# A change to a kernel

A Trainium2 kernel in raw Bass. Each change is traced through the code before it is run; then its result is given, and at the end why.

## The inputs

From the reference program:

~~~python
D_MODEL = 1024
BATCH = 1
SEQ = 256
DEPTH = 2
DEC_BATCH = 1
DEC_SEQ = 256
PAST_LEN = 128
CHUNK = 128
A_GROUPS = 8
A_WIDTH = D_MODEL
A_GROUP_DIM = A_WIDTH // A_GROUPS
B_HEADS = 8
B_HEAD_DIM = D_MODEL // (2 * B_HEADS)
B_WIDTH = B_HEADS * 2 * B_HEAD_DIM
Q_BLOCK = 128
ATTN_SCALE = B_HEAD_DIM ** -0.5
N_BUCKETS = 32
MAX_DIST = 128
D_FF = 2816
CONV_W = 3
EPS = 1e-6
SPLITS = (A_WIDTH, 2 * A_WIDTH, 2 * A_WIDTH + B_WIDTH, 2 * A_WIDTH + 2 * B_WIDTH,
          2 * A_WIDTH + 3 * B_WIDTH, 2 * A_WIDTH + 3 * B_WIDTH + D_MODEL)
IN_COLS = 2 * A_WIDTH + 3 * B_WIDTH + 2 * D_MODEL
kernel_name = "hybrid_sgu_diffattn_encoder"
_drawn_inputs = setup_inputs
def setup_inputs(seed: int = 0) -> dict:
    key = jax.random.key(seed)
    ks = jax.random.split(key, 20)
    f32 = jnp.float32
    nrm = lambda k, shape, scale: jax.random.normal(k, shape, f32) * scale
    return {
        "x_prompt": nrm(ks[0], (BATCH, SEQ, D_MODEL), 1.0),
        "x_sample": nrm(ks[1], (DEC_BATCH, DEC_SEQ, D_MODEL), 1.0),
        "rel_bias": nrm(ks[2], (N_BUCKETS, B_HEADS), 0.5),
        "g_mix": 1.0 + nrm(ks[3], (DEPTH, D_MODEL), 0.02),
        "w_in": nrm(ks[4], (DEPTH, D_MODEL, IN_COLS), D_MODEL ** -0.5),
        "sgu_g": 1.0 + nrm(ks[5], (DEPTH, A_WIDTH), 0.02),
        "sgu_w": nrm(ks[6], (DEPTH, A_GROUPS, CHUNK, CHUNK), 0.5 * CHUNK ** -0.5),
        "sgu_b": 1.0 + nrm(ks[7], (DEPTH, A_GROUPS, CHUNK), 0.1),
        "lam_qk": nrm(ks[8], (DEPTH, 4, B_HEAD_DIM), 0.1),
        "sub_g": 1.0 + nrm(ks[9], (DEPTH, 2 * B_HEAD_DIM), 0.02),
        "w_br": nrm(ks[10], (DEPTH, 2, A_WIDTH, D_MODEL), A_WIDTH ** -0.5),
        "w_out": nrm(ks[11], (DEPTH, D_MODEL, D_MODEL), D_MODEL ** -0.5),
        "g_ffn": 1.0 + nrm(ks[12], (DEPTH, D_MODEL), 0.02),
        "w_up": nrm(ks[13], (DEPTH, D_MODEL, 2 * D_FF), D_MODEL ** -0.5),
        "conv_w": nrm(ks[14], (DEPTH, CONV_W, 2 * D_FF), CONV_W ** -0.5),
        "conv_b": nrm(ks[15], (DEPTH, 2 * D_FF), 0.02),
        "w_down": nrm(ks[16], (DEPTH, D_FF, D_MODEL), D_FF ** -0.5),
        "g_final": 1.0 + nrm(ks[17], (D_MODEL,), 0.02),
    }
def setup_inputs(seed=0):
    import zlib
    import numpy as np
    out = dict(_drawn_inputs(seed))
    spreads = {}
    factors = {'sgu_g': 8.0, 'sub_g': 5.281, 'g_ffn': 3.088, 'conv_b': 2.908, 'g_final': 2.869}
    for name, (base, spread) in spreads.items():
        noise = np.random.default_rng([zlib.crc32(name.encode()), seed]).standard_normal(out[name].shape)
        drawn = base * np.exp(spread * noise) if base else spread * noise
        out[name] = __import__('jax').numpy.asarray(drawn.astype(out[name].dtype))
    for name, factor in factors.items():
        out[name] = (out[name] * factor).astype(out[name].dtype)
    return out
~~~

## The kernel

This version passes the check below. Parts that the changes do not touch are left out, as marked.

~~~python
import math
import numpy as np
import concourse.bass as bass
from concourse import mybir
F32 = mybir.dt.float32
F32R = mybir.dt.float32r
ALU = mybir.AluOpType
ACT = mybir.ActivationFunctionType
AX = mybir.AxisListType
LN_EXP = "natural_log_exp_and_others"
P = 128
D_MODEL = 1024
KT = D_MODEL // P
SEQ = 256
REQS = 2
N = REQS * SEQ
# ... lines 17 to 20 left out
D_FF = 2816
FT = D_FF // P
# ... lines 23 to 27 left out
CW = 256
PAIRS = D_MODEL // CW
FSLOT = D_FF // CW
# ... lines 31 to 37 left out
S_O = S_M2 + 2 * PAIRS
S_F = S_O + PAIRS
S_D = S_F + 2 * FSLOT
SLOTS = S_D + 3 * PAIRS
NS = 8
S_S = S_F + NS
SZ = S_D - S_S
PLAIN = SLOTS - SZ
HALVES = 2 * PLAIN
UNITS = 4 * HEADS
assert SLOTS % 2 == 0 and NS % 2 == 0
def nth(s):
    assert s < S_S or s >= S_D
    return s if s < S_S else s - SZ
# ... lines 52 to 67 left out
def bucket_onehot():
    f = np.float32
    half = N_BUCKETS // 2
    exact = half // 2
    rel = np.arange(-(SEQ - 1), SEQ)
# ... lines 73 to 77 left out
def encoder_kernel(nc, x_prompt, x_sample, rel_bias, g_mix, w_in, sgu_g, sgu_w, sgu_b, lam_qk, sub_g,
# ... lines 79 to 82 left out
    bias_rows = nc.dram_tensor("bias_rows", [HEADS, 2 * SEQ], F32, kind="Internal")
# ... lines 84 to 125 left out
    x_res = sb("x_res", 135, [P, KT, N])
    u_t = sb("u_t", 151, [P, KT, N])
    bias_t = sb("bias_t", 167, [P, HEADS, 3 * P])
    logit = [sb(f"logit{i}", 179 + 2 * i, [P, 2, SEQ]) for i in range(2)]
    attn = [sb(f"attn{i}", 183 + i, [P, SEQ]) for i in range(2)]
    attn_t = [sb(f"attn_t{i}", 185 + 2 * i, [P, 2, SEQ]) for i in range(2)]
# ... lines 132 to 155 left out
    conv = [sb(f"conv{i}", 195 + 2 * i, [P, REQS, SEQ]) for i in range(2)]
    act = [sb(f"act{i}", 131 + 2 * i, [P, REQS, SEQ]) for i in range(2)]
    g_f32 = sb("g_f32", 151, [P, FT, N])
    h = [sb(f"h{j}", kb, [P, 4, N]) for j, kb in enumerate((159, 183))]
    h_t = sb("h_t", 167, [P, 4, 4, SEQ])
    h_low = sb("h_low", 135, [P, KT, N], F32R)
    h_set = sb("h_set", 87, [P, 11, 4, SEQ], F32R)
    s234 = [sb(f"s234_{i}", kb, [P, 12, P]) for i, kb in enumerate((66, 60, 167))]
    m5 = [sb(f"m5_{i}", 72 + i, [P, SEQ]) for i in range(2)]
# ... lines 165 to 176 left out
    buckets = sb("buckets", 157, [N_BUCKETS, 2 * SEQ - 1])
# ... lines 178 to 180 left out
    bias_v = sb("bias_v", 187, [HEADS, 2 * SEQ])
# ... lines 182 to 206 left out
    log_ok, rms_ok = sem("log_ok"), sem("rms_ok")
# ... lines 208 to 226 left out
    conv1_ok, conv0_ok, conv2_ok = sem("conv1_ok"), sem("conv0_ok"), sem("conv2_ok")
    rms_p_ok, h_ok, h_t_ok = sem("rms_p_ok"), sem("h_ok"), sem("h_t_ok")
    h_hi_ok, h_lo_vector, h_lo_pool = sem("h_hi_ok"), sem("h_lo_vector"), sem("h_lo_pool")
    staged, s_add, s_hi, s_lo, s1_low = sem("staged"), sem("s_add"), sem("s_hi"), sem("s_lo"), sem("s1_low")
    block_done, seeded, block_sum = sem("block_done"), sem("seeded"), sem("block_sum")
    spilled2, reloaded2 = sem("spilled2"), sem("reloaded2")
    act_ok, gated_ok, g_hi_ok, g_lo_ok = sem("act_ok"), sem("gated_ok"), sem("g_hi_ok"), sem("g_lo_ok")
    x_in = [[sem(f"x_in{part}{r}") for r in range(REQS)] for part in range(3)]
# ... lines 235 to 250 left out
    X_PARTS = (slice(0, 2 * P), slice(2 * P, 4 * P), slice(4 * P, 8 * P))
# ... lines 252 to 260 left out
        return (o + 2) % 4 if (l, p) == (0, 0) else o
    def par_cols(l, b, n):
        return bank[TRANS][:, 2 * P * l + P * b:2 * P * l + P * b + n]
    def evac_n(l, e):
        return l * EVACS + (e + 1)
    def slot_evac(s, half):
        return 2 * nth(s) + half
    def down_evac(pair, half):
        return 2 * nth(S_D) + 2 * pair + half
    def proj_n(l, s, half, off=0):
        return l * HALVES + off + (2 * nth(s) + half + 1)
    def low_n(l, s, off=0):
        return l * PLAIN + off + nth(s) + 3
    def h_block(j, n):
        return h[j][:, :, SEQ * n:SEQ * (n + 1)]
    def tap(j, ab, t):
        c = C_CONV + (2 * j + ab) * FT + t
        return par[:, c:c + 1]
    def conv_n(l, z, half):
        return l * 2 * (2 * FSLOT) + 2 * (NS + z) + half + 1
# ... lines 281 to 286 stand in the diff
    H_VECTOR, H_POOL = (0, 1, 2, 3), (4, 5, 6)
    H_AT = (0, 1, 3, 5, 6, 8, 9)
    def h_source(q):
        return {0: lambda: h_block(0, 0), 3: lambda: h_block(1, 0), 5: lambda: h_block(1, 1)}[q]() if q in (0, 3, 5) \
            else h_t[:, {1: 0, 2: 1, 4: 2, 6: 3}[q], :, :]
    def h_hi(q):
        return h_set[:, H_AT[q], :, :]
    def h_lo(q):
        if q in (0, 3, 5):
            return h_low[:, 4 * (q > 0):4 * (q > 0) + 4, SEQ * (q == 5):SEQ * (q == 5) + SEQ]
        return h_set[:, H_AT[q] + 1, :, :]
    def half_out(z, half):
        b = 3 * (z % 2)
        return banks[:, b:b + 2, 0:SEQ] if half == 0 else banks[:, b + 2, :].rearrange("p (r n) -> p r n", r=REQS)
    def region(z, r):
        at = 3 * (z % 2)
        b, c = {"c11": (at, 0), "c12": (at + 1, 0), "c21": (at + 2, 0), "c22": (at + 2, 1), "m5": (6, 0)}[r]
        return banks[:, b, SEQ * c:SEQ * (c + 1)]
    def s_temp(z):
        return 2 if z == 0 else z % 2
# ... lines 307 to 328 left out
    def _(sp):
# ... lines 330 to 342 left out
        for r in range(REQS):
            sp.wait_ge(x_in[1][r], 16)
        load_x(2)
        for l in range(DEPTH):
            def load(s, src, off=0, n=8):
                if S_S <= s - 2 < S_D:
                    sp.wait_ge(s_add, 4 * (l * SZ + s - 2 - S_S) + 4)
                    sp.wait_ge(s_lo, 4 * (l * SZ + s - 2 - S_S) + 4)
# ... lines 351 to 365 left out
            for p in range(PAIRS):
                for n in range(4):
# ... lines 368 to 381 left out
                    if (p, n) == (0, 2):
# ... lines 383 to 385 left out
                        sp.dma_start(x_spill.ap(), x_res[:, :, :]).then_inc(spilled, 16)
                        sp.dma_start(sgu_raw[:, :, :], mixing_w).then_inc(sguw_in, 16)
                    if (p, n) == (1, 0):
                        sp.wait_ge(sguw_t, l * 2 + 2)
                        sp.wait_ge(bias_out, 16)
                        toeplitz = bass.AP(bias_rows, 0, [[1, P], [2 * SEQ, HEADS], [1, 3 * P]])
# ... lines 392 to 401 left out
              .then_inc(sgu_in, 16)
            sp.dma_start(sbias_b[:, :, :].rearrange("p g t -> p (g t)"), sbias_row)\
              .then_inc(sgu_in, 16)
            for j in range(1, PAIRS):
                load(S_M1, block_of(w_in, j * CW + COL_GB), off=2 * j)
                load(S_M1 + 1, block_of(br, j * CW, (KT, KT)), off=2 * j)
            for j in range(0, PAIRS):
                load(S_M2, block_of(w_in, j * CW + COL_GA), off=2 * j)
                load(S_M2 + 1, block_of(br, j * CW), off=2 * j)
            sp.wait_ge(ya_lo_ok, l * 8 + 8)
            sp.dma_start(x_res[:, :, :], x_spill.ap()).then_inc(reloaded, 16)
            for j in range(0, PAIRS // 2):
                for n in range(2):
                    load(S_O + n, block_of(w_out, (2 * j + n) * CW), off=2 * j)
            for i in range(0, FSLOT):
                load(S_F + 2 * i, block_of(w_up, i * CW))
                load(S_F + 2 * i + 1, block_of(w_up, i * CW + D_FF))
                if i == 0:
                    sp.wait_ge(evacuated, evac_n(l, slot_evac(S_F - 1, 1)))
                    sp.wait_ge(reloaded2, 16 * l)
# ... lines 422 to 427 stand in the diff
                    for n in range(2):
                        for c, kt in enumerate(DCH):
                            s = S_D + 6 * j + 3 * n + c
                            load(s, block_of(w_down, (2 * j + n) * CW, kt), n=kt[1])
                            if s == S_D + 1:
                                reload()
            else:
                for g in range(2):
                    for c, (k0, n) in enumerate(OCH):
                        s = S_D + 6 * g + c
                        if s < S_D + 2:
                            sp.wait_ge(s_add, 4 * (l * SZ + s - 2 - S_S) + 4)
                            sp.wait_ge(s_lo, 4 * (l * SZ + s - 2 - S_S) + 4)
                        else:
                            sp.wait_ge(lo_vector, low_n(l, s - 2))
                            sp.wait_ge(lo_pool, low_n(l, s - 2))
                        sp.dma_start(raw[s % 2][:, 0:2 * n, :].rearrange("p (k two) c -> p k (two c)", two=2),
                                     w_down[l].rearrange("(t p) c -> p t c", p=P)[:, k0:k0 + n, g * 2 * CW:(g + 1) * 2 * CW])\
                          .then_inc(raw_in[s % 2], 16)
                        if s == S_D + 1:
# ... lines 448 to 451 left out
        sp.wait_ge(spilled2, 16 * DEPTH)
# ... lines 453 to 459 left out
    def _(pool):
# ... lines 461 to 475 left out
        for part, done in ((slice(0, 4), first_lo), (slice(4, 8), lo_pool)):
# ... lines 477 to 479 left out
        for l in range(DEPTH):
            def split(s, off=0, n=8):
                p_ = s % 2
                pool.wait_ge(hi_split, 2 * (l * PLAIN + off) + 2 * (nth(s) + 1))
                for k in range(kd(s), n):
                    last = nc.gpsimd.tensor_tensor(w_lo[p_][:, k, :], raw[p_][:, k, :], f32(w_hi[p_][:, k, :]), ALU.subtract)
                last.then_inc(lo_pool, 1)
# ... lines 487 to 511 left out
            def operand_lo(q):
                pool.wait_ge(h_hi_ok, l * 7 + H_ACT.index(q) + 1)
                if q == 5:
                    pool.wait_ge(spilled2, 16 * l + 16)
                    pool.wait_ge(h_t_ok, l * 4 + 4)
                nc.gpsimd.tensor_tensor(h_lo(q), h_source(q), f32(h_hi(q)), ALU.subtract).then_inc(h_lo_pool, 1)
            def block_lo(z, n):
                Z, p = l * SZ + z, z % 2
# ... lines 520 to 526 left out
            for s in range(S_F + 2, S_S):
# ... lines 528 to 532 left out
            for z in range(1, SZ):
# ... lines 534 to 550 left out
    def _(sc):
        def norm_operands(norm, m, ready, scale):
            sc.wait_ge(evacuated, ready)
            nc.scalar.activation(xg_hi[:, m, :], x_res[:, m, :], ACT.Identity, scale=scale).then_inc(xg_hi_ok, 1)
# ... lines 555 to 558 left out
            nc.scalar.activation(sq[m % 2][:, :], x_res[:, m, :], ACT.Square).then_inc(sq_ok, 1)
        def split_slot(l, s, off=0, n=8, free=True):
            sc.wait_ge(raw_in[s % 2], (l * SLOTS + off) * 8 + 16 * (s // 2 + 1))
            if S_S <= s - 2 < S_D:
                sc.wait_ge(block_done, 7 * (l * SZ + s - 2 - S_S) + 7)
            elif free:
# ... lines 565 to 570 left out
        def norm_rms(norm):
# ... lines 572 to 575 left out
            nc.scalar.activation(rms[:, :], ln_buf[:, :], ACT.Exp, scale=-0.5).then_inc(rms_ok, 1)
        def first_hi(m):
            sc.wait_ge(setup_t, m + 1)
            nc.scalar.activation(xg_hi[:, m, :], x_bank(m)[:, :], ACT.Identity, scale=gain_in0[:, m:m + 1]).then_inc(xg_hi_ok, 1)
# ... lines 580 to 594 left out
        for m in KEPT_ACT:
            sc.wait_ge(xg_lo_ok, m + 1)
            nc.scalar.activation(x_res[:, m, :], x_bank(m)[:, :], ACT.Copy).then_inc(x_kept_act, 1)
        sc.wait_ge(bias_v_ok, 1)
        nc.scalar.dma_start(bias_rows.ap()[:, 0:2 * SEQ - 1], bias_v[:, 0:2 * SEQ - 1]).then_inc(bias_out, 16)
# ... lines 600 to 611 left out
        for l in range(DEPTH):
            if l:
                nc.scalar.preload_act_table_set(LN_EXP)
            def split(s, off=0, n=8, free=True):
                split_slot(l, s, off, n, free)
            def qk_hi(p, o):
# ... lines 618 to 624 left out
                for m in range(2):
                    rows = slice(64 * m, 64 * m + 64)
                    last = nc.scalar.activation(dst[rows, m, :], t[rows, :], ACT.Copy)
                last.then_inc(qk_hi_ok, 1)
                if o >= 2:
                    for m in range(2):
                        rows, other = slice(64 * m, 64 * m + 64), slice(64 - 64 * m, 128 - 64 * m)
                        last = nc.scalar.activation(dst[other, m, :], t[rows, :], ACT.Copy)
                    last.then_inc(k_dup_ok, 1)
            def k_copy(p, half):
                h = 2 * p + half
                sc.wait_ge(qk_lo_vector, l * 16 + 4 * p + (turn_of(l, p, 2 + half) + 1))
                for m in range(2):
                    rows, other = slice(64 * m, 64 * m + 64), slice(64 - 64 * m, 128 - 64 * m)
# ... lines 639 to 687 left out
            def attention_window(r, i):
# ... lines 689 to 698 left out
                elif r + 1 < PAIRS:
# ... lines 700 to 793 left out
                                         merged[half][:, :], ACT.Copy).then_inc(m_hi_ok, 1)
            for n in range(PAIRS):
                split(S_O + n + 1)
                for half in range(2):
                    m = 2 * n + half
                    norm_operands(2 * l + 1, m, evac_n(l, slot_evac(S_O + n, half)), par[:, C_FFN + m:C_FFN + m + 1])
            def operand_hi(q):
                if q in (0, 3, 5):
                    sc.wait_ge(h_ok, l * KT + (4 if q == 0 else 8))
                else:
                    sc.wait_ge(h_t_ok, l * 4 + {1: 1, 2: 2, 4: 3, 6: 4}[q])
                nc.scalar.activation(h_hi(q), h_source(q), ACT.Copy).then_inc(h_hi_ok, 1)
            def conv_centre(n, half):
                ab, i = n % 2, n // 2
                sc.wait_ge(evacuated, evac_n(l, slot_evac(S_F + n, half)))
                if ab == 0 and i:
                    sc.wait_ge(gated_ok, (l * FSLOT + i - 1) * 2 + half + 1)
                if ab:
                    sc.wait_ge(act_ok, (l * FSLOT + i) * 2 + half + 1)
                nc.scalar.activation(conv[half][:, :, :], up_bank(n, half).rearrange("p (r n) -> p r n", r=REQS), ACT.Identity,
# ... lines 814 to 824 stand in the diff
            def block_hi(z, n):
                Z, p = l * SZ + z, z % 2
                t = s_temp(z)
                out, src = ((a1_hi[p][:, :, :], raw[p][:, :, 0:P]), (s1_hi[p][:, :, :], stage_bank()),
                            (s234_hi[t][:, :, :], s234[t][:, :, :]), (a22_hi[p][:, :, :], raw[p][:, 4:8, P:2 * P]))[n]
                if n == 0:
                    sc.wait_ge(raw_in[p], l * SLOTS * 8 + 16 * ((S_S + z) // 2 + 1))
                    if z < 2:
                        sc.wait_ge(proj_done, proj_n(l, S_S + z - 2, 1))
                    else:
# ... lines 835 to 840 stand in the diff
                if z >= 2 and n == 1:
                    sc.wait_ge(block_sum, 2 * (Z - 2) + 2)
                if n == 0 and z == 0:
                    sc.wait_ge(conv2_ok, conv_n(l, -2, 1))
                if n == 2 and z == 0:
                    sc.wait_ge(conv2_ok, conv_n(l, -1, 0))
                sc.wait_ge(block_done, 7 * Z + n + 1)
                out = (region(z, "c12"), m5[z % 2][:, :], region(z, "c21"))[n]
                nc.scalar.activation(out, region(z, ("c11", "m5", "c12")[n]), ACT.Copy).then_inc(seeded, 1)
            def block_centre(z, half):
                Z, ab, i = l * SZ + z, z % 2, (NS + z) // 2
                if half == 0:
# ... lines 853 to 894 stand in the diff
                if z:
                    for half in range(2):
                        block_centre(z - 1, half)
                seed(z, 0)
                if z < SZ - 1:
                    block_hi(z + 1, 0)
                    seed(z, 1)
                    block_hi(z + 1, 1)
                    block_hi(z + 1, 2)
                else:
                    seed(z, 1)
                    split(S_D, n=DCH[0][1] if l < DEPTH - 1 else 2 * OCH[0][1])
                    gated_hi(0)
                seed(z, 2)
                if z < SZ - 1:
                    block_hi(z + 1, 3)
                else:
                    for t in (1, 2):
                        gated_hi(t)
                if z % 2:
                    for half in range(2):
                        gelu(i, half)
                if z < SZ - 2:
                    stage(z + 2)
            for t in range(3, 5):
                gated_hi(t)
            for half in range(2):
                block_centre(SZ - 1, half)
# ... lines 923 to 925 left out
            for t in range(8, FSLOT):
# ... lines 927 to 966 left out
    def _(ve):
# ... lines 968 to 974 left out
        def low_sum(norm):
            ve.wait_ge(sum_hi_ok, norm)
            nc.vector.tensor_tensor(sum_lo[:, :], sq_sum[:, :], f32(sum_hi[:, :]), ALU.subtract).then_inc(sum_lo_ok, 1)
        def split_x(norm, m, ready, gain):
            ve.wait_ge(evacuated, ready)
            ve.wait_ge(xg_hi_ok, norm * KT + (m + 1))
            nc.vector.scalar_tensor_tensor(xg_lo[:, m, :], x_res[:, m, :], gain, f32(xg_hi[:, m, :]),
                                           ALU.mult, ALU.subtract).then_inc(xg_lo_ok, 1)
# ... lines 983 to 987 left out
        def first_lo_part(m):
            ve.wait_ge(xg_hi_ok, m + 1)
            nc.vector.scalar_tensor_tensor(xg_lo[:, m, :], x_bank(m)[:, :], gain_in0[:, m:m + 1],
                                           f32(xg_hi[:, m, :]), ALU.mult, ALU.subtract).then_inc(xg_lo_ok, 1)
        def keep_x(m):
            nc.vector.tensor_copy(x_res[:, m, :], x_bank(m)[:, :]).then_inc(x_kept, 1)
        first_weights(slice(0, 2), first_raw_in[0], first_hi_ok)
        first_weights(slice(2, 4), first_raw_in[1], hi_split)
        ve.wait_ge(table_t, 1)
        nc.vector.tensor_copy(bias_v[:, 0:2 * SEQ - 1], bank[3][0:HEADS, 0:2 * SEQ - 1]).then_inc(bias_v_ok, 1)
        for m in range(2):
            first_lo_part(m)
        first_weights(slice(4, 8), raw_in[0], hi_split)
# ... lines 1001 to 1012 left out
        for t in range(TOK):
            diag = nc.vector.tensor_scalar(sq_sum[:, t * P:(t + 1) * P], ident[:, :], x_ssq[:, t:t + 1], None, ALU.mult)
        diag.then_inc(sum_ok, KT - 1)
        def first_parameters():
# ... lines 1017 to 1021 left out
            for layer in range(DEPTH):
                nc.vector.tensor_tensor(lam_pr[:, layer], pairs[:, layer, :, 0, :], pairs[:, layer, :, 1, :], ALU.mult)\
# ... lines 1024 to 1026 left out
        def first_lambda():
# ... lines 1028 to 1036 left out
            for layer in range(DEPTH):
                nc.vector.tensor_scalar(par_all[:, layer, C_SUBS:C_SUBS + 1], par_all[:, layer, C_SUB:C_SUB + 1],
                                        1.0 - lam_init(layer), None, ALU.mult).then_inc(lam_ok, 1)
            ve.wait_ge(lam_ok, 3 * DEPTH)
        for l in range(DEPTH):
# ... lines 1042 to 1046 left out
            def split(s, off=0):
                p_ = s % 2
                ve.wait_ge(hi_split, 2 * (l * PLAIN + off) + (2 * nth(s) + 1))
                nc.vector.tensor_tensor(w_lo[p_][:, 0:kd(s), :], raw[p_][:, 0:kd(s), :], f32(w_hi[p_][:, 0:kd(s), :]),
                                        ALU.subtract).then_inc(lo_vector, 1)
            def qk_lo(p, o):
# ... lines 1053 to 1055 left out
                for m in range(2):
                    rows, other = slice(64 * m, 64 * m + 64), slice(64 - 64 * m, 128 - 64 * m)
# ... lines 1058 to 1060 left out
            def evac_round(p, place_n, half):
# ... lines 1062 to 1065 left out
                if n < 2:
                    if p == 0 and turn_of(l, p, 2 * n + half) == 0:
                        ve.wait_ge(rms_ok, 2 * l + 1)
# ... lines 1069 to 1073 left out
                    elif n == 0 and p:
                        ve.wait_ge(k_dup_ok, l * HEADS + 2 * p + (half - 1))
                    nc.vector.tensor_tensor(qk_f32[half][:, :], b[:, :], rms[:, :], ALU.mult).then_inc(evacuated, 1)
                if n == 3:
# ... lines 1078 to 1083 left out
                    for t in (2 * half, 2 * half + 1):
                        dst = va[:, p - 1:p + 1, t, :] if p % 2 else v_tok[p // 2][:, :, t, :]
                        nc.vector.tensor_scalar(dst, bank[t][:, :].rearrange("p (two c) -> p two c", two=2), rms_col[:, t:t + 1], None, ALU.mult)\
                          .then_inc(evacuated, 1)
            def softmax_in(r, i):
# ... lines 1089 to 1094 left out
                rel = bias_t[:, head:head + 1, last:last - SEQ if last >= SEQ else None:-1].to_broadcast([P, 2, SEQ])
                nc.vector.scalar_tensor_tensor(
                    logit[i % 2][:, :, :], bank[LOGIT + i % 2][:, :].rearrange("p (m k) -> p m k", m=2),
                    ATTN_SCALE, rel, ALU.mult, ALU.add).then_inc(biased, 1)
# ... lines 1099 to 1101 left out
            def softmax_out(r, i):
# ... lines 1103 to 1107 left out
                nc.vector.scalar_tensor_tensor(map_ratio[i % 2][:, :], inv[:, 1:2], par[:, C_LAM:C_LAM + 1],
                                               exp_sum[i % 2][:, 0:1], ALU.mult, ALU.mult).then_inc(ratio_ok, 1)
# ... lines 1110 to 1112 left out
                nc.vector.scalar_tensor_tensor(attn[i % 2][:, :], logit[i % 2][:, 1, :], map_ratio[i % 2][:, :],
                                               logit[i % 2][:, 0, :], ALU.mult, ALU.add).then_inc(attn_ok, 1)
            def head_scale(h):
                ve.wait_ge(head_rms_ok, l * HEADS + h + 1)
                inv = map_inv[:, h % 2, :, 0:1]
                nc.vector.tensor_tensor(inv, inv, head_rms[:, :].unsqueeze(2), ALU.mult).then_inc(head_wt_ok, 1)
# ... lines 1119 to 1121 left out
                nc.vector.tensor_tensor(head_o[:, :].rearrange("p (t d) -> p t d", t=4),
                                        bank[HEAD][:, :].rearrange("p (t d) -> p t d", t=4),
                                        inv.to_broadcast([P, 4, P]), ALU.mult).then_inc(head_o_ok, 1)
# ... lines 1125 to 1134 left out
            def head_lo(h):
                ve.wait_ge(yb_hi_ok, l * HEADS + h + 1)
                turned_head = head_f[:, h, :] if h < HEADS - 1 else bank[TRANS][:, :]
                nc.vector.scalar_tensor_tensor(yb_lo[:, h, :], turned_head, par[:, C_SUBS:C_SUBS + 1],
                                               f32(yb_hi[:, h, :]), ALU.mult, ALU.subtract).then_inc(yb_lo_ok, 1)
            for i in range(8):
# ... lines 1141 to 1146 left out
                if l and i == 0:
                    low_sum(2 * l)
# ... lines 1149 to 1159 left out
            for r in range(PAIRS):
                if r == 0:
                    softmax_in(0, 0)
                for i in range(8):
# ... lines 1164 to 1176 left out
                    elif r + 1 < PAIRS:
# ... lines 1178 to 1193 left out
                    else:
                        s, half = S_U + i // 2, i % 2
                        ve.wait_ge(proj_done, proj_n(l, s, half))
                        nc.vector.tensor_tensor(u_t[:, i, :], bank[2 * (s % 2) + half][:, :], rms[:, :], ALU.mult)\
# ... lines 1198 to 1204 left out
            def spatial_gating(j, last_head=False):
# ... lines 1206 to 1209 left out
                for t in range(TOK):
                    nc.vector.scalar_tensor_tensor(
                        va_n[:, t, :], va[:, bass.ds(j, 1), t, :].rearrange("p a c -> p (a c)"), va_rms[:, t:t + 1],
                        gain_b[:, bass.ds(j * CW, CW)], ALU.mult, ALU.mult).then_inc(va_n_ok, 1)
                split(S_M1 + 1, off=2 * j)
                for half in range(2):
                    ve.wait_ge(evacuated, evac_n(l, slot_evac(S_M1 - 1, half)) + 4 * j)
                    ve.wait_ge(proj_done, proj_n(l, S_M1, half, 4 * j))
                    nc.vector.tensor_tensor(gate[half][:, :], bank[half][:, :], rms[:, :], ALU.mult)\
# ... lines 1219 to 1231 left out
                for half in range(2):
                    ve.wait_ge(mix_b_ok, l * 8 + 2 * j + (half + 1))
                    nc.vector.tensor_tensor(mix[half][:, :], mix[half][:, :], tile(u_t, half), ALU.mult)\
# ... lines 1235 to 1239 left out
                for half in range(2):
                    ve.wait_ge(proj_done, proj_n(l, S_M1 + 1, half, 4 * j))
                    ve.wait_ge(gate_ok, l * 16 + 2 * j + (half + 1))
                    nc.vector.tensor_tensor(tile(half_m, half), bank[2 + half][:, :], gate[half][:, :], ALU.mult)\
# ... lines 1244 to 1247 left out
            with ve.Fori(0, PAIRS) as j:
# ... lines 1249 to 1251 left out
                for half in range(2):
                    ve.wait_ge(evacuated, evac_n(l, slot_evac(S_M2 - 1, half)) + 4 * j)
                    ve.wait_ge(proj_done, proj_n(l, S_M2, half, 4 * j))
                    nc.vector.tensor_tensor(gate[half][:, :], bank[half][:, :], rms[:, :], ALU.mult)\
                      .then_inc(evacuated, 1)
                split(S_M2 + 2, off=2 * j)
                for half in range(2):
                    ve.wait_ge(proj_done, proj_n(l, S_M2 + 1, half, 4 * j))
                    ve.wait_ge(gate_ok, l * 16 + 8 + 2 * j + (half + 1))
                    nc.vector.tensor_tensor(merged[half][:, :], bank[2 + half][:, :], gate[half][:, :], ALU.mult)\
                      .then_inc(evacuated, 1)
                    ve.wait_ge(evacuated, evac_n(l, slot_evac(S_M2 + 1, half)) + 4 * j)
                    nc.vector.tensor_tensor(merged[half][:, :], merged[half][:, :], tile(half_m, half), ALU.add)\
                      .then_inc(merged_ok, 1)
                for half in range(2):
                    ve.wait_ge(m_hi_ok, l * 8 + 2 * j + (half + 1))
                    nc.vector.tensor_tensor(tile(m_lo, half), merged[half][:, :], f32(tile(m_hi, half)), ALU.subtract)\
                      .then_inc(m_lo_ok, 1)
            ve.wait_ge(reloaded, l * 16 + 16)
            for n in range(PAIRS):
                split(S_O + n + 1)
                for half in range(2):
                    m, s = 2 * n + half, S_O + n
                    ve.wait_ge(proj_done, proj_n(l, s, half))
                    nc.vector.tensor_tensor(x_res[:, m, :], bank[2 * (s % 2) + half][:, :], x_res[:, m, :], ALU.add)\
                      .then_inc(evacuated, 1)
                    split_x(2 * l + 1, m, evac_n(l, slot_evac(s, half)), par[:, C_FFN + m:C_FFN + m + 1])
            def conv_count(ab, i, half):
                return (l * FSLOT + i) * 4 + 2 * ab + half + 1
            def evacuate(n, half):
                ve.wait_ge(proj_done, proj_n(l, S_F + n, half))
                nc.vector.tensor_tensor(up_bank(n, half), up_bank(n, half), rms[:, :], ALU.mult).then_inc(evacuated, 1)
            def normalise(m):
# ... lines 1285 to 1303 stand in the diff
                    ve.wait_ge(h_ok, l * KT + 8)
                    nc.vector.tensor_tensor(out, h_block(0, 1), h_block(0, 0), ALU.subtract).then_inc(h_t_ok, 1)
                if n == 1:
                    ve.wait_ge(h_t_ok, 4 * l + 1)
                    nc.vector.tensor_tensor(out, h_block(1, 1), h_t[:, 0, :, :], ALU.subtract).then_inc(h_t_ok, 1)
                if n == 2:
                    nc.vector.tensor_tensor(out, h_block(1, 1), h_block(0, 1), ALU.subtract).then_inc(h_t_ok, 1)
                if n == 3:
                    ve.wait_ge(h_t_ok, 4 * l + 2)
                    nc.vector.tensor_tensor(out, h_block(1, 0), h_t[:, 1, :, :], ALU.subtract).then_inc(h_t_ok, 1)
            def operand_lo(q):
                ve.wait_ge(h_hi_ok, l * 7 + H_ACT.index(q) + 1)
                if q in (0, 3):
                    ve.wait_ge(spilled2, 16 * l + 16)
                nc.vector.tensor_tensor(h_lo(q), h_source(q), f32(h_hi(q)), ALU.subtract).then_inc(h_lo_vector, 1)
            def block_adds(z):
                Z, r, t = l * SZ + z, raw[z % 2], s_temp(z)
                a11, a12, a22 = r[:, 0:4, 0:P], r[:, 4:8, 0:P], r[:, 4:8, P:2 * P]
                s2, s3, s4 = s234[t][:, 0:4, :], s234[t][:, 4:8, :], s234[t][:, 8:12, :]
# ... lines 1323 to 1329 stand in the diff
                    ve.wait_ge(s_hi, 4 * (Z - 2) + 3)
                    ve.wait_ge(s_lo, 4 * (Z - 2) + 3)
                nc.vector.tensor_tensor(s3, a11, stage_bank(), ALU.subtract).then_inc(s_add, 1)
                nc.vector.tensor_tensor(stage_bank(), stage_bank(), a22, ALU.add).then_inc(s_add, 1)
                ve.wait_ge(s_add, 4 * Z + 2)
                nc.vector.tensor_tensor(s2, stage_bank(), a11, ALU.subtract).then_inc(s_add, 1)
                ve.wait_ge(s_add, 4 * Z + 3)
                nc.vector.tensor_tensor(s4, a12, s2, ALU.subtract).then_inc(s_add, 1)
            def block_low(z):
                Z, p = l * SZ + z, z % 2
                ve.wait_ge(s_hi, 4 * Z + 2)
                nc.vector.tensor_tensor(s1_lo[p][:, :, :], stage_bank(), f32(s1_hi[p][:, :, :]), ALU.subtract).then_inc(s1_low, 1)
            def block_sums(z):
                Z = l * SZ + z
                ve.wait_ge(seeded, 3 * Z + 3)
                ve.wait_ge(block_done, 7 * Z + 5)
                nc.vector.tensor_tensor(region(z, "c22"), region(z, "c21"), m5[z % 2][:, :], ALU.add).then_inc(block_sum, 1)
                ve.wait_ge(block_done, 7 * Z + 6)
                nc.vector.tensor_tensor(region(z, "c12"), region(z, "c12"), m5[z % 2][:, :], ALU.add).then_inc(block_sum, 1)
            def gated_lo(t):
# ... lines 1350 to 1400 stand in the diff
            if l == DEPTH - 1:
                def out_sum(g, t):
                    cols = slice(2 * CW * g, 2 * CW * (g + 1))
                    if g == 0:
                        ve.wait_ge(proj_done, proj_n(l, S_D + 5, t // 2))
                    else:
                        ve.wait_ge(out_done, t + 1)
                    nc.vector.tensor_tensor(y_tok[:, t, cols], bank[OUT_BANK[g][t]][:, :], x_tk[:, t, cols], ALU.add)                      .then_inc(y_add_ok, 1)
                def turn_residual(a):
                    if a == 0:
                        ve.wait_ge(block_done, 7 * DEPTH * SZ)
                        ve.wait_ge(reloaded2, 16 * DEPTH)
                    for c in range(4):
                        src = x_res[32 * a:32 * a + 32, :, :].rearrange("f m (t c q) -> f m t c q", t=TOK, c=4)[:, :, :, c, :]
                        dst = x_tk[32 * c:32 * c + 32, :, :].rearrange("q t (m a f) -> q m t a f", m=KT, a=4)[:, :, :, a, :]
                        last = nc.vector.transpose(dst, src)
                    last.then_inc(x_tk_ok, 1)
                for n in range(2, 12):
                    split(S_D + n)
                    if n <= 5:
# ... lines 1421 to 1425 left out
                    if n == 9:
                        ve.wait_ge(gain_in, 16)
                        ve.wait_ge(y_sq_ok, TOK)
                        for t in range(TOK):
                            nc.vector.tensor_tensor(y_tok[:, t, 0:2 * CW], y_tok[:, t, 0:2 * CW],
                                                    gain_fin[:, 0:2 * CW], ALU.mult).then_inc(y_gain_ok, 1)
                break
            for j in range(PAIRS):
# ... lines 1434 to 1439 left out
                for half in range(2):
                    m = 2 * j + half
                    ve.wait_ge(proj_done, proj_n(l, S_D + 3 * j + 2, half))
                    nc.vector.tensor_tensor(x_res[:, m, :], bank[2 * (j % 2) + half][:, :], x_res[:, m, :], ALU.add)\
                      .then_inc(evacuated, 1)
                    split_x(2 * l + 2, m, evac_n(l, down_evac(j, half)), par[:, C_NEXT + m:C_NEXT + m + 1])
        def out_last(t):
            ve.wait_ge(y_rms_ok, t + 1)
            nc.vector.scalar_tensor_tensor(y_tok[:, t, 2 * CW:4 * CW], y_tok[:, t, 2 * CW:4 * CW], y_rms[:, t:t + 1],
                                           gain_fin[:, 2 * CW:4 * CW], ALU.mult, ALU.mult).then_inc(y_ok[0], 1)
# ... lines 1450 to 1457 left out
    def _(pe):
# ... lines 1459 to 1473 left out
        def turn_part(part, tiles, between=None):
            for r in range(REQS):
# ... lines 1476 to 1478 left out
                for m in tiles:
                    for t in (2 * r, 2 * r + 1):
                        last = turn_x(t, m)
                    if r == REQS - 1:
# ... lines 1483 to 1486 left out
        nc.tensor.matmul(bank[3][0:HEADS, 0:2 * SEQ - 1], table[:, :], buckets[:, :], start=True, stop=True).then_inc(table_t, 1)
        first_wide = [w[:, :, :].rearrange("p (k two) c -> p k (two c)", two=2) for w in (w_hi[0], w_hi[1], w_lo[0], w_lo[1])]
        def first_values():
# ... lines 1490 to 1510 left out
            for r in range(REQS):
# ... lines 1512 to 1544 left out
        for l in range(DEPTH):
# ... lines 1546 to 1549 left out
            def product(out, s, half, x_hi, x_lo, kt, k0=0, first=True, last=True, before_k=None, k_pool=None):
                cols, w = slice(half * P, (half + 1) * P), s % 2
# ... lines 1552 to 1574 left out
            def token_half(s, half):
# ... lines 1576 to 1581 left out
                for t in (2 * half, 2 * half + 1):
                    cols = slice(t * P, (t + 1) * P)
# ... lines 1584 to 1600 left out
            def logits(r, i):
# ... lines 1602 to 1611 left out
                q0 = req * SEQ + qt * P
                for m in range(2):
                    for k_part in (k_hi, k_lo):
                        mm = nc.tensor.matmul(bank[LOGIT + i % 2][:, m * SEQ:(m + 1) * SEQ], q_st[h][:, m, q0:q0 + P],
                                              k_part[h][:, m, req * SEQ:(req + 1) * SEQ],
# ... lines 1617 to 1627 left out
            def values(a):
# ... lines 1629 to 1635 left out
                elif a:
# ... lines 1637 to 1649 left out
            for n in range(4):
                for half in range(2):
                    if (l, n, half) == (0, 0, 0):
                        first_values()
                    elif (l, n) == (0, 1):
                        second_values(half)
                    elif kind(l, 0, n) < 2:
                        feature_half(S_R + n, half, xg_hi, xg_lo,
                                     before_k=x_ready(2 * l) if n + half == 0 else None)
                    elif l:
# ... lines 1660 to 1668 left out
                    if l and (n, half) == (1, 0):
                        pe.wait_ge(rms_ok, 2 * l + 1)
# ... lines 1671 to 1683 left out
            for r in range(PAIRS):
                for i in range(8):
# ... lines 1686 to 1698 left out
                    elif r + 1 < PAIRS:
# ... lines 1700 to 1718 left out
            for heads in (range(HEADS - 1), range(HEADS - 1, HEADS)):
                for half in range(2):
# ... lines 1721 to 1730 left out
                    cols = slice(half * P, (half + 1) * P)
# ... lines 1732 to 1758 left out
            feature_half(S_F, 0, xg_hi, xg_lo, before_k=x_ready(2 * l + 1))
            feature_half(S_F, 1, xg_hi, xg_lo)
            sum_partitions(2 * l + 1)
            for half in range(2):
                feature_half(S_F + 1, half, xg_hi, xg_lo)
            for n in range(2, NS):
                for half in range(2):
                    if n > 2:
                        pe.wait_ge(conv2_ok, conv_n(l, n - 3 - NS, half))
                    feature_half(S_F + n, half, xg_hi, xg_lo, out=up_bank(n, half))
            def blocks(z):
                Z, p, t = l * SZ + z, z % 2, s_temp(z)
# ... lines 1771 to 1780 left out
                def operand(q):
                    if z == 0 and q in H_VECTOR:
                        pe.wait_ge(h_lo_vector, 4 * l + H_VECTOR.index(q) + 1)
                    elif z == 0:
                        pe.wait_ge(h_lo_pool, 3 * l + H_POOL.index(q) + 1)
                if z < 2:
                    pe.wait_ge(conv2_ok, conv_n(l, z - 2, z))
                else:
                    pe.wait_ge(conv2_ok, conv_n(l, z - 2, 1))
# ... lines 1790 to 1811 left out
            for z in range(SZ):
# ... lines 1813 to 1815 left out
            with pe.Fori(0, PAIRS // 2) as jj:
                for jn in range(2):
                    for c, (k0, n) in enumerate(DCH):
                        s = S_D + 3 * jn + c
                        split_ready(s, 6 * jj)
                        for half in range(2):
                            if c == 0:
                                pe.wait_ge(conv2_ok, conv_n(l, SZ - 2 + jn, 1))
# ... lines 1824 to 1829 left out
        for g in range(2):
            for c, (k0, n) in enumerate(OCH):
# ... lines 1832 to 1836 left out
                for t in range(TOK):
                    cols, out = slice(t * P, (t + 1) * P), bank[OUT_BANK[g][t]]
                    if (g, c, t) in ((0, 0, 0), (1, 0, 0)):
                        pe.wait_ge(conv2_ok, conv_n(l, SZ - 2 + g, 1))
# ... lines 1841 to 1851 left out
                    elif t % 2:
# ... lines 1853 to 1856 left out
_OUTS = [((1, SEQ, D_MODEL), "float32"), ((1, SEQ, D_MODEL), "float32")]
# ... lines 1858 to 1871 left out
~~~

## The check

Each version is built for the chip and then run in the instruction-level simulator with its race detector on. The run must end, and the outputs must be finite and agree with the reference within bounds. A version can fail by a data race, a semaphore race, a deadlock, NaN or inf, wrong values, a read of memory that it has not written, or a refusal by the build. The simulator fills memory that was never written with NaN and refuses most reads of bytes that still belong to an earlier tile. The race detector takes semaphore waits and drains, with what follows from them, as order. Queue order serves between TensorE's matmuls and transposes, except in the row-tile case below; on another engine it does not order a compute instruction's write after an earlier compute instruction's read, whatever the distance. It also counts as data races, when nothing orders them, two engines on one PSUM bank and 32-partition quadrant, reads included; two matmuls from different row tiles of one tiling mode into one bank and quadrant; and two Pool instructions in which different Q7 cores both read or both write the same 16 partitions, the cores being counted from each operand's start partition. A wait on an engine's compute instruction covers its earlier compute instructions. Most reads of SBUF or PSUM bytes last written under another tensor's name are refused, padding included.

## Change 1, to the kernel above

~~~diff
--- before.py
+++ after.py
@@ -281,6 +281,8 @@
     def up_bank(n, half):
         return bank[2 * (n % 3) + half]
     STAGE = 7
+    def conv_of(z, half):
+        return conv[half][:, :, :] if z % 2 == 0 or z < 0 else x_res[:, 2 * half:2 * half + 2, SEQ:2 * SEQ]
     def stage_bank():
         return bank[STAGE].rearrange("p (k c) -> p k c", k=4)
     H_ACT = (0, 3, 5, 1, 2, 4, 6)
@@ -422,6 +424,7 @@
                     sp.dma_start(x_spill2.ap(), x_res[:, :, :]).then_inc(spilled2, 16)
             def reload():
                 sp.wait_ge(block_done, 7 * (l + 1) * SZ)
+                sp.wait_ge(gated_ok, (l + 1) * FSLOT * 2)
                 sp.dma_start(x_res[:, :, :], x_spill2.ap()).then_inc(reloaded2, 16)
             if l < DEPTH - 1:
                 for j in range(0, PAIRS // 2):
@@ -814,11 +817,14 @@
                                      bias=tap(3, ab, 2 * i + half), scale=tap(1, ab, 2 * i + half)).then_inc(conv1_ok, 1)
             def gelu(i, half):
                 sc.wait_ge(conv2_ok, (l * FSLOT + i) * 4 + (half + 1))
+                if l + i:
+                    sc.wait_ge(gated_ok, (l * FSLOT + i - 1) * 2 + (half + 1))
                 nc.scalar.activation(act[half][:, :, :], conv[half][:, :, :], ACT.Gelu_apprx_tanh).then_inc(act_ok, 1)
             def stage(z):
                 sc.wait_ge(raw_in[z % 2], l * SLOTS * 8 + 16 * ((S_S + z) // 2 + 1))
                 if z == 0:
                     sc.wait_ge(h_ok, l * KT + KT)
+                    sc.wait_ge(spilled2, 16 * l + 16)
                 else:
                     sc.wait_ge(s1_low, l * SZ + z)
                 nc.scalar.activation(stage_bank(), raw[z % 2][:, 0:4, P:2 * P], ACT.Copy).then_inc(staged, 1)
@@ -835,6 +841,8 @@
                         sc.wait_ge(block_done, 7 * (Z - 2) + 7)
                 if n in (1, 2):
                     sc.wait_ge(s_add, 4 * Z + 2 + n)
+                if n == 2 and z == 0:
+                    sc.wait_ge(h_lo_pool, l * 3 + 3)
                 nc.scalar.activation(out, src, ACT.Copy).then_inc(s_hi, 1)
             def seed(z, n):
                 Z = l * SZ + z
@@ -853,42 +861,45 @@
                     sc.wait_ge(block_sum, 2 * Z + 2)
                 else:
                     sc.wait_ge(block_done, 7 * Z + 7)
-                if ab == 0:
+                if ab or z == 0:
                     sc.wait_ge(gated_ok, (l * FSLOT + i - 1) * 2 + half + 1)
-                if ab:
-                    sc.wait_ge(act_ok, (l * FSLOT + i) * 2 + half + 1)
-                nc.scalar.activation(conv[half][:, :, :], half_out(z, half), ACT.Identity,
+                else:
+                    sc.wait_ge(act_ok, (l * FSLOT + i - 1) * 2 + half + 1)
+                if z == 1:
+                    sc.wait_ge(spilled2, 16 * l + 16)
+                nc.scalar.activation(conv_of(z, half), half_out(z, half), ACT.Identity,
                                      bias=tap(3, ab, 2 * i + half), scale=tap(1, ab, 2 * i + half)).then_inc(conv1_ok, 1)
             def gated_hi(t):
                 sc.wait_ge(gated_ok, (l * FSLOT + t) * 2 + 2)
                 sc.wait_ge(block_done, 7 * (l * SZ + SZ - 1) + (1, 2, 2, 3, 3, 4, 5, 5, 6, 7, 7)[t])
                 nc.scalar.activation(g_hi[:, 2 * t:2 * t + 2, :], g_f32[:, 2 * t:2 * t + 2, :], ACT.Copy).then_inc(g_hi_ok, 2)
             for n in range(NS):
-                if n < NS - 1:
-                    split(S_F + n + 1)
                 if n == 0:
+                    split(S_F + 1)
                     round_sum(2 * l + 1)
                     nc.scalar.preload_act_table_set(LN_EXP)
                     norm_rms(2 * l + 1)
                     nc.scalar.activation(bank[HEAD][:, :], ln_buf[:, :], ACT.Exp, scale=-0.5).then_inc(rms_p_ok, 1)
-                if n == NS - 1:
-                    stage(0)
                 for half in range(2):
                     conv_centre(n, half)
                     if n % 2 == 0:
                         gelu(n // 2, half)
-                    if n == 3 and half == 0:
-                        for q in H_ACT[0:3]:
-                            operand_hi(q)
-                    if n == 4 and half == 0:
-                        for q in H_ACT[3:5]:
-                            operand_hi(q)
-                    if n == 4 and half == 1:
-                        for q in H_ACT[5:7]:
-                            operand_hi(q)
-                    if n == NS - 1 and half == 0:
-                        for b in range(4):
-                            block_hi(0, b)
+                    if half == 0:
+                        if n == 0:
+                            split(S_F + 2)
+                        if n == 3:
+                            operand_hi(0)
+                        if 4 <= n <= 6:
+                            for q in H_ACT[2 * n - 7:2 * n - 5]:
+                                operand_hi(q)
+                        if n == NS - 1:
+                            for b in range(4):
+                                block_hi(0, b)
+                    elif n < NS - 2:
+                        if n:
+                            split(S_F + n + 2)
+                    elif n == NS - 2:
+                        stage(0)
             stage(1)
             for z in range(SZ):
                 i = (NS + z - 1) // 2
@@ -1285,19 +1296,22 @@
                 ve.wait_ge(rms_p_ok, l + 1)
                 nc.vector.scalar_tensor_tensor(h[m // 4][:, m % 4, :], x_res[:, m, :], par[:, C_FFN + m:C_FFN + m + 1],
                                                bank[HEAD][:, :], ALU.mult, ALU.mult).then_inc(h_ok, 1)
-            def convolve(ab, i, half, u):
-                c, k, t = conv[half], conv_count(ab, i, half), 2 * i + half
+            def convolve(z, half, u):
+                n = NS + z
+                c, k, t, ab = conv_of(z, half), conv_count(n % 2, n // 2, half), 2 * (n // 2) + half, n % 2
                 ve.wait_ge(conv1_ok, k)
                 nc.vector.scalar_tensor_tensor(c[:, :, 1:SEQ], u[:, :, 0:SEQ - 1], tap(0, ab, t),
                                                c[:, :, 1:SEQ], ALU.mult, ALU.add).then_inc(conv0_ok, 1)
                 ve.wait_ge(conv0_ok, k)
                 nc.vector.scalar_tensor_tensor(c[:, :, 0:SEQ - 1], u[:, :, 1:SEQ], tap(2, ab, t),
                                                c[:, :, 0:SEQ - 1], ALU.mult, ALU.add).then_inc(conv2_ok, 1)
-                if ab:
-                    ve.wait_ge(conv2_ok, k)
-                    ve.wait_ge(act_ok, (l * FSLOT + i) * 2 + (half + 1))
-                    nc.vector.tensor_tensor(g_f32[:, t, :], act[half][:, :, :].rearrange("p r n -> p (r n)"),
-                                            c[:, :, :].rearrange("p r n -> p (r n)"), ALU.mult).then_inc(gated_ok, 1)
+            def multiply(z, half):
+                n = NS + z
+                k, i = conv_count(1, n // 2, half), n // 2
+                ve.wait_ge(conv2_ok, k)
+                ve.wait_ge(act_ok, (l * FSLOT + i) * 2 + (half + 1))
+                nc.vector.tensor_tensor(g_f32[:, 2 * i + half, :].rearrange("p (r n) -> p r n", r=REQS), act[half][:, :, :],
+                                        conv_of(z, half), ALU.mult).then_inc(gated_ok, 1)
             def h_sum(n):
                 out = h_t[:, n, :, :]
                 if n == 0:
@@ -1323,7 +1337,7 @@
                 ve.wait_ge(staged, Z + 1)
                 if z == 0:
                     ve.wait_ge(h_lo_vector, l * 4 + 4)
-                    ve.wait_ge(h_lo_pool, l * 3 + 3)
+                    ve.wait_ge(h_t_ok, l * 4 + 4)
                 elif z < 3:
                     ve.wait_ge(proj_done, proj_n(l, S_S - 1, 1))
                 else:
@@ -1350,51 +1364,53 @@
                 ve.wait_ge(g_hi_ok, (l * FSLOT + t) * 2 + 2)
                 nc.vector.tensor_tensor(g_lo[:, 2 * t:2 * t + 2, :], g_f32[:, 2 * t:2 * t + 2, :],
                                         f32(g_hi[:, 2 * t:2 * t + 2, :]), ALU.subtract).then_inc(g_lo_ok, 2)
+            split(S_F + 1)
+            low_sum(2 * l + 1)
+            ve.wait_ge(rms_ok, 2 * l + 2)
             for n in range(NS):
-                if n < NS - 1:
-                    split(S_F + n + 1)
-                if n == 0:
-                    low_sum(2 * l + 1)
-                    ve.wait_ge(rms_ok, 2 * l + 2)
                 for half in range(2):
                     evacuate(n, half)
-                    if n == NS - 1 and half == 0:
-                        block_adds(0)
-                    if n == NS - 1 and half == 1:
-                        block_adds(1)
-                    convolve(n % 2, n // 2, half, up_bank(n, half).rearrange("p (r n) -> p r n", r=REQS))
-                    if n == 1:
-                        for m in range(2 * half, 2 * half + 2):
-                            normalise(m)
-                    if n == 2:
-                        for m in range(4 + 2 * half, 6 + 2 * half):
+                    if 1 <= n <= 2:
+                        for m in range(4 * n + 2 * half - 4, 4 * n + 2 * half - 2):
                             normalise(m)
                     if n == 3:
                         for q in range(2 * half, 2 * half + 2):
                             h_sum(q)
                     if n in (4, 5):
                         operand_lo(H_VECTOR[2 * (n - 4) + half])
+                    if half == 0 and n < NS - 1 and n:
+                        split(S_F + n + 1)
+                    if n == NS - 2 and half == 1:
+                        block_adds(0)
                     if n == NS - 1 and half == 0:
                         block_low(0)
+                    if n == NS - 1 and half == 1:
+                        block_adds(1)
+                    convolve(n - NS, half, up_bank(n, half).rearrange("p (r n) -> p r n", r=REQS))
+                    if n % 2:
+                        multiply(n - NS, half)
             block_low(1)
             block_sums(0)
             for z in range(1, SZ):
-                i = (NS + z - 1) // 2
                 if z < SZ - 1:
                     block_adds(z + 1)
                 for half in range(2):
-                    convolve((z - 1) % 2, i, half, half_out(z - 1, half))
+                    convolve(z - 1, half, half_out(z - 1, half))
                     if z < SZ - 1 and half == 0:
                         block_low(z + 1)
                 if z == SZ - 1:
                     split(S_D)
-                    gated_lo(0)
                 block_sums(z)
-            for t in range(1, 4):
+                if z % 2 == 0:
+                    for half in range(2):
+                        multiply(z - 1, half)
+            for t in range(4):
                 gated_lo(t)
             for half in range(2):
-                convolve(1, FSLOT - 1, half, half_out(SZ - 1, half))
+                convolve(SZ - 1, half, half_out(SZ - 1, half))
                 gated_lo(4 + half)
+            for half in range(2):
+                multiply(SZ - 1, half)
             split(S_D + 1)
             for t in range(6, FSLOT):
                 gated_lo(t)
~~~

### Trace

1. Hunks in order.
- `conv_of`: conv output of odd z ≥ 0 becomes `x_res[:, 2*half:2*half+2, 256:512]`; otherwise `conv[half]`.
- `reload`: adds a `gated_ok` wait.
- `gelu`: adds a `gated_ok` wait. `stage(0)`: adds a `spilled2` wait.
- `block_hi`: adds `h_lo_pool` for n = 2, z = 0.
- `block_centre`: new waits and target. ACT up loop: splits, `operand_hi` and `stage(0)` move.
- `convolve` loses its product, which becomes `multiply`.
- `block_adds(0)`: `h_t_ok` replaces `h_lo_pool`.
- VectorE up loop and block loop: reordered.

2. New bytes. `x_res` and `h_low` both sit at 135 KiB with shape [128, 8, 512]. `h_lo(0)` takes tiles 0:4, columns 0:256. `h_lo(3)` takes tiles 4:8, columns 0:256. `h_lo(5)` takes tiles 4:8, columns 256:512. `conv_of` takes tiles 0:2 and 2:4, columns 256:512, which is the quarter left over. `block_centre` writes all of it under the name `x_res` before `convolve` reads it. The spill reads the old values, and `if z == 1: sc.wait_ge(spilled2, 16 * l + 16)` orders the first overwrite. The reload waits for all 22 products of the layer through `gated_ok`. The aliasing closes on these lines.

3. Operand legality. `conv_of` gives [128, 2, 256] fp32 in SBUF, and `multiply` views `g_f32` as [128, 2, 256], so the shapes agree. All starts are multiples of 4 bytes.

4. Splits. ACT now splits S_F+1 and S_F+2 during n = 0, then S_F+n+2 at half 1 for n = 1..5, ending with S_F+7. VectorE splits S_F+1 up front, then S_F+n+1 at half 0 for n = 1..6. For n = 1 it needs `hi_split` of S_F+2, which ACT issues at n = 0, half 0. For n = 6 it needs S_F+7, which ACT issues at n = 5, half 1. Every slot is split once on each engine and in order. The free-buffer waits of `split_slot` are left out in part; nothing is guessed there.

5. First trips, l = 0. At n = 0, VectorE does `evacuate(0,0)`, `convolve(-8,0)`, `evacuate(0,1)`, `convolve(-8,1)`. ACT does `conv_centre(0,0)`, then `gelu(0,0)`, which waits `conv2_ok` ≥ 1 and is met. At n = 1, VectorE evacuates, normalises tiles 0 to 3, convolves and multiplies. `normalise` needs `rms_p_ok`, raised by ACT at the top of n = 0. At n = 2 tiles 4 to 7 follow, so `h_ok` reaches 8. `gelu(1,0)` needs `gated_ok` ≥ 1, met by `multiply(-7,0)`. These trips run.

6. n = 3. VectorE runs `h_sum(0..3)`, which needs `h_ok` 8 and its own `h_t_ok` counts. ACT after `conv_centre(3,0)` now issues `operand_hi(0)` only, so `h_hi_ok` = 1. The removed lines issued `H_ACT[0:3]` there.

7. n = 4, half 0. Does `operand_lo` still find its operands? VectorE runs `evacuate(4,0)`, then `operand_lo(H_VECTOR[0])`, that is q = 0, which waits `h_hi_ok` ≥ `H_ACT.index(0) + 1` = 1. It is met, and the `spilled2` wait is met by the DMA queue. Then come `split(S_F+5)` and `convolve(-4,0)`. ACT runs `conv_centre(4,0)`, `gelu(2,0)` and then `H_ACT[2*4-7 : 2*4-5]` = `H_ACT[1:3]` = (3, 5). `h_hi_ok` becomes 3.

8. n = 4, half 1. VectorE runs `evacuate(4,1)`, then `operand_lo(H_VECTOR[1])`, that is q = 1. With `H_ACT = (0, 3, 5, 1, 2, 4, 6)`, the index of 1 is 3, so the wait is `h_hi_ok` ≥ 4. Only `operand_hi` raises this semaphore in the printed lines, and it stands at 3. The fourth increment belongs to n = 5: `H_ACT[3:5]` = (1, 2), issued at half 0 after `conv_centre(5,0)`.

9. Can ACT reach that point? At n = 4, half 1 it runs `conv_centre(4,1)`, whose evacuation is done, then `gelu(2,1)`, which waits `conv2_ok` ≥ 2·4 + 2 = 10. The tenth increment is that of `convolve(-4, 1)`. In the new VectorE loop `convolve` stands after `operand_lo`, so VectorE has not issued it. Even past the gelu, `conv_centre(5,0)` waits for `evacuate(5,0)`, also later on VectorE. VectorE waits for ACT's fourth operand, and ACT waits for VectorE's tenth `conv2_ok`. The cycle is closed. In the old order, `H_ACT[3:5]` was issued at n = 4, half 0, and `convolve` preceded `operand_lo`.

10. The Trainium skill (architecture overview) says each engine has its own instruction stream and that engines meet only through semaphores, and its PSUM page calls the ScalarE and VectorE queues strict FIFO, so neither queue passes its waiting instruction. PE and Pool supply neither `h_hi_ok` nor `conv2_ok` in any printed line.

11. A second place has the same shape. At n = 6, half 1, VectorE runs `block_adds(0)` before `convolve(-2,1)`, and it waits `staged` ≥ 1. ACT runs `gelu(3,1)` before `stage(0)`, and that gelu waits `conv2_ok` ≥ 14, which is `convolve(-2,1)`. This would hang too, were step 9 passed.

12. The block loop, briefly. `multiply(z-1)` runs for even z, after `block_sums(z)`, and covers z-1 = 1, 3, ..., 11; `multiply(13)` comes at the end. ACT issues `gelu` for odd z in the trip before, so those waits have a source. Nothing there is reached earlier than step 9.

13. Weighing. No unordered access was found in the trips before n = 4, and the aliasing of `x_res` holds. The circular wait at n = 4, half 1 of layer 0 follows from program order on two queues, so it occurs on every schedule. The forecast is a deadlock, with ACT held in `gelu(2,1)` and VectorE in `operand_lo(1)`.

Verdict before the run: it deadlocks (chance of passing: 3 in 100).

### Result

The version deadlocked.

~~~text
DeadlockException: Deadlock detected!
simulate(): machine quiescent with 19 timeline(s) still parked — deadlock:
  core 0 I-10371: parked on SemWait { wait: SyncWait { sync_type: semaphore, id: 105, ant_name: Some("lo_vector"), wait_mode: sem_ge_imm, wait_value: Some(49), wait_reg: None }, receive_overhead_ns: 12 }
  core 0 I-2508: parked on SemWait { wait: SyncWait { sync_type: semaphore, id: 166, ant_name: Some("conv2_ok"), wait_mode: sem_ge_imm, wait_value: Some(10), wait_reg: None }, receive_overhead_ns: 4 }
  core 0 I-366: parked on SemWait { wait: SyncWait { sync_type: semaphore, id: 105, ant_name: Some("lo_vector"), wait_mode: sem_ge_imm, wait_value: Some(49), wait_reg: None }, receive_overhead_ns: 0 }
  core 0 I-5624: parked on SemWait { wait: SyncWait { sync_type: semaphore, id: 170, ant_name: Some("h_hi_ok"), wait_mode: sem_ge_imm, wait_value: Some(4), wait_reg: None }, receive_overhead_ns: 7 }
[cut]
~~~

## Trying a fix

Steps 7 to 9 found this: h_hi_ok 4 is the wait of operand_lo(1), conv2_ok 10 that of gelu(2, 1). Taking q = 3 second lets VectorE reach convolve. Step 11's same slip needs block_adds(0) behind convolve. The two lo_vector 49 waits likely follow.

~~~diff
--- before.py
+++ after.py
@@ -287,5 +287,5 @@
         return bank[STAGE].rearrange("p (k c) -> p k c", k=4)
     H_ACT = (0, 3, 5, 1, 2, 4, 6)
-    H_VECTOR, H_POOL = (0, 1, 2, 3), (4, 5, 6)
+    H_VECTOR, H_POOL = (0, 3, 1, 2), (4, 5, 6)
     H_AT = (0, 1, 3, 5, 6, 8, 9)
     def h_source(q):
@@ -1381,6 +1381,4 @@
                     if half == 0 and n < NS - 1 and n:
                         split(S_F + n + 1)
-                    if n == NS - 2 and half == 1:
-                        block_adds(0)
                     if n == NS - 1 and half == 0:
                         block_low(0)
@@ -1388,4 +1386,6 @@
                         block_adds(1)
                     convolve(n - NS, half, up_bank(n, half).rearrange("p (r n) -> p r n", r=REQS))
+                    if n == NS - 2 and half == 1:
+                        block_adds(0)
                     if n % 2:
                         multiply(n - NS, half)
~~~

operand_lo(3) needs h_hi_ok 2, issued at n = 4, half 0; q = 1 and 2 then need 4 and 5, issued at n = 5, half 0. PE takes its counts from H_VECTOR.index, so they follow the order. stage(0) can follow gelu(3, 1). The main risk is Pool: its left-out order of splits and operand_lo(4), which now waits for n = 6, may close another cycle. Slightly better than even. Chance of passing: 57 in 100.

The patched version deadlocked.

~~~text
DeadlockException: Deadlock detected!
simulate(): machine quiescent with 48 timeline(s) still parked — deadlock:
  core 0 I-10382: parked on DeviceAcquire { device: Engine { engine: PE, component: WAIT_STAGE }, role: OTHER, parts: DeviceParts { mask: 65535, mode: 0 } }
  core 0 I-10382: parked on SemWait { wait: SyncWait { sync_type: semaphore, id: 106, ant_name: Some("lo_pool"), wait_mode: sem_ge_imm, wait_value: Some(49), wait_reg: None }, receive_overhead_ns: 29 }
  core 0 I-10383: parked on DeviceAcquire { device: Engine { engine: PE, component: WAIT_STAGE }, role: OTHER, parts: DeviceParts { mask: 65535, mode: 0 } }
  core 0 I-10384: parked on DeviceAcquire { device: Engine { engine: PE, component: WAIT_STAGE }, role: OTHER, parts: DeviceParts { mask: 65535, mode: 0 } }
[cut]
~~~

### A second try, on top of the first

The first fault is gone and another that it hid shows: the queues now pass operand_lo at n = 4. PE waits for lo_pool 49. By low_n this is one slot, and the first run left lo_vector 49 open where VectorE still owed split(S_F + 6), so the slot is S_F + 6. Pool likely runs operand_lo(4), which needs h_hi_ok 6, before that split; its loop is left out. ACT holds 5 after H_ACT[3:5], since the change issues H_ACT[5:7] only at n = 6, behind conv_centre(6, 0). That waits for evacuate(6, 0), hence for PE's slot S_F + 6. The old code issued all seven at n = 4. A repair that holds whichever Pool operand stands there must supply counts 6 and 7 before anything of n = 6; issuing H_ACT[3:7] at n = 5 does so.

~~~diff
--- before.py
+++ after.py
@@ -890,6 +890,6 @@
                         if n == 3:
                             operand_hi(0)
-                        if 4 <= n <= 6:
-                            for q in H_ACT[2 * n - 7:2 * n - 5]:
+                        if n in (4, 5):
+                            for q in H_ACT[1:3] if n == 4 else H_ACT[3:7]:
                                 operand_hi(q)
                         if n == NS - 1:
~~~

At n = 5, half 0, conv_centre needs only slot S_F + 5, which Pool has split, and h_t_ok already stands at 4. ACT then raises h_hi_ok to 7, so no Pool operand can hold split(S_F + 6). Still behind this are the moved block_adds(0), the left-out Pool and PE lines of the block loop, and races over x_res and conv. The printed waits there trace through, so passing is somewhat likelier than not. Chance of passing: 68 in 100.

The patched version passed the check.

The run confirms the three edits together (not run on a chip), none alone, and not the guess at Pool's left-out loop, on which "must supply counts 6 and 7" rests. It cures the deadlock, giving up the operand pair at n = 6 and `block_adds(0)` ahead of `convolve`; for the latter, `stage(0)` before `gelu(3, 1)` could serve instead. "issued all seven at n = 4": three came at n = 3. "needs only slot": `conv_centre` also waits for `act_ok`.

## Why change 1 failed

The code's own program orders decide the case: a wait must not stand ahead of an increment that its producer needs first. Before the change, `convolve` preceded `operand_lo`, and `H_ACT[3:5]` came at n = 4, half 0. The second fault breaks the same rule, likely through Pool, with PE between the engines. The Trainium skill (debugging hangs) lists an unsatisfiable set of semaphore waits as a cause of kernel hangs, so a chip would hang too (not run).

The trace in hindsight. The forecast of a deadlock was right. Steps 7 to 9 decided it, and they hold.

Step 4 left the free-buffer waits of `split_slot` open. The results do not test them alone, but the patched version keeps those split positions and passes.

Step 11's second cycle was never reached, and both tries were patched against it. Step 10 looked at PE and Pool only as sources of `h_hi_ok` and `conv2_ok`. The trace did not ask what Pool's own waits on `h_hi_ok` hold up, and the first try showed a further cycle of waits there, likely through Pool.

To carry over. When a change moves producers later on one engine and consumers earlier on another, recount for each trip every wait that each engine issues ahead of the increment the other one needs, and do so for every engine that waits on the moved semaphore.
